# A change to a kernel

A Trainium2 kernel in raw Bass. Each change is traced through the code before it is run; then its result is given, and at the end why.

## The inputs

From the reference program:

~~~python
D_MODEL = 1024
BATCH = 1
SEQ = 256
DEPTH = 1
HEAD_DIM = 64
N_SWA_HEADS = 8
N_SWA_KV = 2
WINDOW = 128
BLOCK = 128
N_DSA_HEADS = 4
N_IDX_HEADS = 4
IDX_DIM = 64
TOPK_MAX = 256
N_MEM_HEADS = 4
MEM_LEN = 256
N_BRANCH = 3
D_FF = 4 * D_MODEL
ROPE_THETA = 10000.0
EPS = 1e-6
SWA_WIDTH = N_SWA_HEADS * HEAD_DIM
SWA_KV_WIDTH = N_SWA_KV * HEAD_DIM
DSA_WIDTH = N_DSA_HEADS * HEAD_DIM
MEM_WIDTH = N_MEM_HEADS * HEAD_DIM
IN_SPLITS = (SWA_WIDTH, SWA_KV_WIDTH, SWA_KV_WIDTH,
             DSA_WIDTH, HEAD_DIM, HEAD_DIM,
             N_IDX_HEADS * IDX_DIM, IDX_DIM, N_IDX_HEADS,
             MEM_WIDTH, N_BRANCH * D_MODEL)
D_IN = sum(IN_SPLITS)
DEPTH_2 = 2
N_A_LAYERS = DEPTH_2 // 2
N_B_LAYERS = DEPTH_2 - N_A_LAYERS
DN_ALPHA = (2.0 * DEPTH_2) ** 0.25
DN_BETA = (8.0 * DEPTH_2) ** -0.25
LN_EPS = 1e-5
FFN_DIM = int(math.ceil(8 * D_MODEL / 3 / 256)) * 256
SGU_HIDDEN = 4 * D_MODEL
SGU_HALF = SGU_HIDDEN // 2
SGU_GROUPS = 8
SGU_CHUNK = 128
N_HEADS = 16
def setup_inputs(seed=0):
    out = dict(first_inputs(seed))
    for name, value in second_inputs(seed + 1).items():
        if name != "x":
            out[name + "_2"] = value
    return out
def setup_inputs(seed=0):
    import zlib
    import numpy as np
    out = dict(_drawn_inputs(seed))
    spreads = {}
    factors = {'g_mix': 3.291,
     'b_gate': 8.0,
     'sinks': 23.624,
     'g_mem': 8.0,
     'g_mlp': 3.131,
     'g_final': 2.758,
     'rel_table_2': 4.062,
     'sgu_ln_g_2': 8.0,
     'sgu_ln_b_2': 51.02,
     'sgu_b_s_2': 4.737,
     'cmp_b1_2': 22.891}
    for name, (base, spread) in spreads.items():
        noise = np.random.default_rng([zlib.crc32(name.encode()), seed]).standard_normal(out[name].shape)
        drawn = base * np.exp(spread * noise) if base else spread * noise
        out[name] = jnp.asarray(drawn.astype(out[name].dtype))
    for name, factor in factors.items():
        out[name] = (out[name] * factor).astype(out[name].dtype)
    return out
~~~

## The kernel

This version passes the check below. Parts that the changes do not touch are left out, as marked.

~~~python
from contextlib import ExitStack
import numpy as np
import concourse.bass as bass
from concourse import mybir
F32 = mybir.dt.float32
I32 = mybir.dt.int32
BF16 = mybir.dt.bfloat16
F32R = mybir.dt.float32r
ACT = mybir.ActivationFunctionType
ALU = mybir.AluOpType
AX = mybir.AxisListType
P = 128
S = 256
NB = S // P
D = 1024
KT = D // P
HD = 64
UNIT = 2048
UC = UNIT // KT
# ... lines 20 to 29 left out
C_QS, C_KS, C_VS, C_QD, C_KD, C_VD, C_QI, C_KI, C_WI, C_QM, C_GATE = (
# ... lines 31 to 33 left out
LAST_WIDE = C_QM - 4 * UC
N_IDX = 4
TOPK = min(256, S // 4)
T_QS, T_KS, T_QD, T_KD, T_QI, T_KI, T_QM, N_QKT = 0, 4, 5, 7, 8, 10, 11, 13
N_TURN = T_QM
R_COLS = T_QM * P
MLP_CHUNKS = 4 * D // UC
FFN = 2816
FFN_CHUNKS = FFN // UC
# ... lines 43 to 68 left out
def plan_units():
    u = [("proj", i) for i in range(N_PROJ)] + [("memkv", i) for i in range(2)]
    u += [("gate", i) for i in range(12)]
# ... lines 72 to 80 left out
            out += [("w1", f, c), ("w3", f, c), ("w2", f, c - 1)]
        return out + [("w2", f, FFN_CHUNKS - 1)]
    u += ffn(0)
    u += [("sv", i) for i in range(8)] + [("su", i) for i in range(8)] + [("so", i) for i in range(8)]
    u += ffn(1)
    u += [("kv", i) for i in KV_ORDER]
    u += ffn(2)
    u += [("qg", 0)] + [("q", i) for i in range(4)] + [("wo", i) for i in range(4)]
# ... lines 89 to 94 stand in the diff
        ("G", 7, 1), ("V", 2), ("G", 8, 0), ("S", 3, 1), ("G", 8, 1), ("G", 9, 0), ("G", 9, 1), ("T", 3), ("G", 10, 0),
        ("V", 3), ("G", 10, 1), ("G", 11, 0), ("G", 11, 1)]
ACT1 = [("G", 1, 0), ("G", 1, 1), ("R", "gate", 4), ("G", 2, 0), ("E", 0), ("G", 2, 1), ("R", "gate", 5), ("G", 3, 0),
        ("T", 0), ("E", 1), ("G", 3, 1), ("R", "gate", 6), ("G", 4, 0), ("O", 0), ("G", 4, 1), ("T", 1), ("E", 2),
        ("R", "gate", 7), ("G", 5, 0), ("G", 5, 1), ("O", 1), ("R", "gate", 8), ("N", 2), ("G", 6, 0),
        ("G", 6, 1), ("T", 2), ("R", "gate", 9), ("G", 7, 0), ("G", 7, 1), ("O", 2), ("R", "gate", 10), ("G", 8, 0), ("E", 3),
        ("G", 8, 1), ("R", "gate", 11), ("G", 9, 0), ("G", 9, 1), ("T", 3), ("G", 10, 0), ("R", "pswa", 0), ("O", 3),
        ("G", 10, 1), ("R", "pswa", 1), ("G", 11, 0), ("G", 11, 1), ("R", "pdm", 0)]
def plan_tiles():
# ... lines 104 to 108 left out
    def shared_norm(n, tiles):
        return half_norm(n, 0) + [("n", n, 1, 0), tiles[0], ("n", n, 1, 1), tiles[1]]
# ... lines 111 to 117 left out
        out = []
        for s in steps:
            if s[0] == "G":
                out += [("g", 2 * s[1] + s[2])]
            elif s[0] == "T":
                out += [("T", s[1], p) for p in range(4)]
        return out
# ... lines 125 to 131 stand in the diff
    names += [("ma", 2, 0), ("hm", 0), ("hm", 1), ("rel",), ("ma", 2, 1)]
    names += [("ma", c, f) for c in range(3, MLP_CHUNKS) for f in range(2)]
    names += ffn(0)
    names += shared_norm(4, [("sv", 0, b) for b in range(NB)])
    names += [("sv", g, b) for g in range(1, 4) for b in range(NB)]
    names += [("su", i) for i in range(15)] + [("mix", i) for i in range(2)] + [("su", 15)]
    names += [("mix", i) for i in range(2, 16)]
# ... lines 139 to 154 left out
    held, out, turn = [0] * 8, {}, 0
    begun = {}
    for seq, name in enumerate(names):
        if name[0] == "n" and name[1] in (3, 4, 5, 6, 8) and name[2:] == (0, 0):
            f = {n: f for f, n in TOK.items()}.get(name[1])
            tiles = {4: ("sv", 0), 6: ("kv",)}.get(name[1], ("f", f, 0))
            for tile in (name, tiles + (0,), ("n", name[1], 0, 1), tiles + (1,)):
                begun[tile], turn = turn % 4, turn + 1
# ... lines 163 to 170 left out
        elif name[0] == "spread":
# ... lines 172 to 186 left out
        elif name in (("pt", N_PAIR - 2, 3), ("pt", N_PAIR - 1, 2)):
            bank, turn = (turn + 1) % 4, turn + 1
        elif name in (("ov", N_PAIR - 2), ("pt", N_PAIR - 1, 3)):
            bank, turn = (turn - 1) % 4, turn + 1
        else:
            bank, turn = turn % 4, turn + 1
# ... lines 193 to 209 left out
def plan_split_slots():
    slots, turn = [], 0
    for name in SPLIT_NAMES:
# ... lines 213 to 216 left out
        else:
            slots.append(turn % SPLIT)
            turn += 1
# ... lines 220 to 223 left out
def by_token(name):
    if name[0] in ("w1", "w3"):
        return name[1] in TOK and name[2] == 0
    return name[0] == "sv" or name[0] == "proj" and name[1] < WIDE_PROJ or name in (("mu", 0), ("mu", 1), ("kv", KV_ORDER[0]), ("kv", KV_ORDER[1]))
# ... lines 228 to 240 left out
def width(name):
    if name in (("proj", WIDE_PROJ - 2), ("proj", WIDE_PROJ - 1)):
        return 4 * LAST_WIDE
    return KT * (3 * NH if name == ("qg", 0) else UC)
# ... lines 245 to 272 left out
for _s in MIX1:
# ... lines 274 to 283 left out
def two_blocks(nc, t, out):
    ctx = ExitStack()
    with ctx:
# ... lines 287 to 306 left out
        gain_rows = sb("gain_rows", [P, 2, D])
        gain_bc, bias_bc = gain_rows[:, 0, :], gain_rows[:, 1, :]
# ... lines 309 to 316 left out
        with nc.sbuf_tensor("arena", [P, ARENA], F32) as arena:
# ... lines 318 to 333 left out
        mv = sb("mv", [P, NB, 2])
# ... lines 335 to 357 left out
        def take(at, *shape, of=None):
            n = int(np.prod(shape))
            a = (arena if of is None else of)[:, at[0]:at[0] + n]
# ... lines 361 to 367 left out
        prob_early = [a.rearrange("p (k s) -> p k s", k=8)
                      for a in (xn_flat, gain_rows[:].rearrange("p b d -> p (b d)"))]
        idx_tmp = xn_flat[:, 0:S]
        at = [0]
        mem_rows = gain_rows[:]
# ... lines 373 to 382 left out
        at = [2 * KT * S]
        rel_rows = take(at, NH)[0:33]
        onehot = take(at, N_REL)[0:33]
        rel_out = take(at, N_REL)
        rel_wide = take(at, P)[0:33]
        at = [2 * KT * S]
        proj = take(at, NB, C_GATE)
# ... lines 390 to 395 stand in the diff
        vm = take(at, NB, S)
        isc = take(at, NB, S)
        maskD = take(at, NB, S)
        def gate_tile(i):
            return gate_rest[:, i, :] if i < 6 else shared_rows[:, (i - 6) * S:(i - 5) * S]
        both_hT = (hT_hi, hT_lo)
        both_two = (two[:, 0], two[:, 1])
# ... lines 403 to 446 left out
        tile_done = sem("tile_done")
# ... lines 448 to 461 left out
        angle_ready, trig_ready = sem("angle_ready"), sem("trig_ready")
        roped_ready = sem("roped_ready")
# ... lines 464 to 488 left out
        dve_step, act_step, pool_step = sem("dve_step"), sem("act_step"), sem("pool_step")
# ... lines 490 to 494 left out
        def tile_copied(eng, name):
            eng.wait_ge(tile_read[TILES[name][0]], TILES[name][1] + 1)
# ... lines 497 to 518 left out
            def link(ins):
                ins.then_inc(step, 1)
                count[0] += 1
                eng.wait_ge(step, count[0])
# ... lines 523 to 525 left out
        def attention(n):
            tiles = []
            if n < 2:
                for h in range(8):
# ... lines 530 to 532 left out
                    tiles.append((qkT[part, T_QS + j, n * P:(n + 1) * P], qkT[part, T_KS, 0:w], w,
                                  mask_swa[:, S - w:S], 0.125, sinks[:, h:h + 1],
                                  [proj[:, k, C_VS + kv * HD:C_VS + (kv + 1) * HD] for k in range(n + 1)],
                                  64 * (h % 2), (h // 2) * P))
            else:
                for b in range(NB):
                    for h in (0, 2, 1, 3):
                        part = slice(64 * (h % 2), 64 * (h % 2) + 64)
                        qs = slice(b * P, (b + 1) * P)
                        o = (64 * (h % 2), (h // 2) * S + b * P)
                        if n == 2:
                            tiles.append((qkT[part, T_QM + h // 2, qs], kmT[part, h // 2, :], S, zeros[:, :], 0.125,
                                          GONE, [vm[:, k, h * HD:(h + 1) * HD] for k in range(NB)], *o))
                        else:
                            w = P * (b + 1)
                            tiles.append((qkT[part, T_QD + h // 2, qs], qkT[part, T_KD, 0:w], w, maskD[:, b, 0:w],
                                          0.125, GONE,
                                          [proj[:, k, C_VD:C_VD + HD] for k in range(b + 1)], *o))
            return tiles
# ... lines 552 to 572 left out
        def _(sp):
            def up(w, c0, n=UC):
                return w.rearrange("(k p) c -> p k c", p=P)[:, :, c0:c0 + n]
            def wide(w, c0, half, n=2 * UC):
# ... lines 577 to 585 left out
            def source(name):
                kind, i = name[0], name[-1]
                return {
                    "proj": lambda: wide(w_in, i // 2 * 2 * UC, i % 2, width(name) // 4) if i < WIDE_PROJ else up(w_in, C_QM),
                    "memkv": lambda: up(t["w_mem_kv"][0], i * UC),
                    "gate": lambda: up(w_in, C_GATE + i * UC),
                    "pswa": lambda: t["w_proj_swa"][0].rearrange("(k p) c -> p k c", p=P)[:, :, i * 512:(i + 1) * 512],
                    "wout": lambda: down(t["w_out"][0], i),
                    "mu": lambda: up(t["w_mlp_in"][0], i * UC) if i > 1 else wide(t["w_mlp_in"][0], 0, i),
                    "md": lambda: down(t["w_mlp_out"][0], i),
                    "w1": lambda: w1[name[1]][:, :, i * UC:(i + 1) * UC],
                    "w3": lambda: w3[name[1]][:, :, i * UC:(i + 1) * UC],
                    "w2": lambda: w2[name[1]][i],
                    "sv": lambda: wide(t["sgu_w_in_2"][0], SGU + i // 2 * 2 * UC, i % 2),
                    "su": lambda: up(t["sgu_w_in_2"][0], i * UC),
                    "so": lambda: down(t["sgu_w_out_2"][0], i),
                    "kv": lambda: up(t["kv_w_2"], i * UC),
                    "qg": lambda: up(t["nsa_w_qg_2"][0], D, 48),
                    "q": lambda: up(t["nsa_w_qg_2"][0], i * UC),
                    "wo": lambda: down(t["nsa_w_o_2"][0], i),
                }[kind]()
            def wide_pair(name):
                if name[0] == "kv":
                    return [(t["kv_w_2"], i * UC) for i in KV_ORDER[0:2]], KV_ORDER.index(name[1])
                f = name[1]
                return [(t[w][f // 2, f % 2], 0) for w in ("ffn_w1_2", "ffn_w3_2")], ("w1", "w3").index(name[0])
            def load(name):
# ... lines 613 to 621 left out
                if from_two_places(name):
                    pair, half = wide_pair(name)
                    for j, (w, c0) in enumerate(pair):
                        sp.dma_start(ring[:, u % SLOTS, :].rearrange("p (k c) -> p k c", k=4)[:, :, j * UC:(j + 1) * UC],
                                     wide(w, c0, half, UC)).then_inc(arrived[u % SLOTS], 16)
# ... lines 627 to 634 left out
            def load_loop(first, turns, sources, between=None):
                u, q = UNITS[first], SPLITS[first]
                load(first)
                if between:
                    between()
# ... lines 640 to 649 left out
            def column(w, c):
                return lambda i: w[:, :, bass.ds(sp.snap(i * (c[0] * UC) + c[1] * UC), UC)]
# ... lines 652 to 673 left out
            def load_piece(j):
                u, k0, k1 = PIECES[j]
                dst = ring[:, u, k0 * 2 * UC:k1 * 2 * UC].rearrange("p (k c) -> p k c", k=k1 - k0)
                sp.dma_start(dst, source(("proj", u))[:, k0:k1, :]).then_inc(arrived[u] if k1 == 4 else piece_in[j], 16)
# ... lines 678 to 687 left out
            load(("proj", 3))
# ... lines 689 to 691 left out
            for i in range(4, N_PROJ):
                load(("proj", i))
            sp.dma_start(memT, t["memT"]).then_inc(memT_in, 16)
            sp.dma_start(mem_rows, t["mem"][0].rearrange("(b p) d -> p b d", p=P)).then_inc(mem_in, 16)
            some("memkv", 2)
            some("gate", 12)
# ... lines 698 to 733 left out
        def _(pe):
# ... lines 735 to 753 left out
            def turn(o, a, n=P):
# ... lines 755 to 843 left out
            def first_units(n, units, tiles):
# ... lines 845 to 848 left out
                def lows_made(b, h):
                    tile_copied(pe, ("n", n, b, h))
                o = {}
                have(units[0])
                o[0] = open_tile(tiles[0])
# ... lines 854 to 867 left out
                o[1] = open_tile(tiles[1])
# ... lines 869 to 881 left out
            def turn_rows(n, b, h):
# ... lines 883 to 888 left out
                for k in range(4):
                    ins = turn(o[:, k * P:(k + 1) * P], rows[:, b, (h * 4 + k) * P:(h * 4 + k + 1) * P])
# ... lines 891 to 913 left out
            def some(u, b, w, a, ks=range(4), stop=False):
                return wide_products(o[b], ("proj", u), u % 2, b, w, a, ks, stop)
            def piece(j):
# ... lines 917 to 929 left out
                    some(u, b, 0, 1, ks)
                if last:
                    have(("proj", u))
                else:
                    pe.wait_ge(piece_lo, piece_at(j))
                for b in range(NB):
                    ins = some(u, b, 1, 0, ks, stop=u == 1)
# ... lines 937 to 947 stand in the diff
                    if u % 2:
                        ins.then_inc(tile_done, 1)
                owed[0] += 1
            def spread(i):
                pe.wait_ge(diag_ready, i + 1)
                place = open_tile(("spread", i))
                for b in range(NB):
                    ins = mm(place[:, b * P:(b + 1) * P], ones[:, :], diag[:, i, b, :], True, True)
                    settle(ins)
                ins.then_inc(tile_done, 1)
            pe.wait_ge(ones_made, 1)
            for j, (u, _, k1) in enumerate(PIECES):
# ... lines 960 to 967 stand in the diff
            have(("proj", WIDE_PROJ))
            for f in range(2):
                place = open_tile(("qm", f))
                up_T_split(place[:, 0:S], parts(("proj", WIDE_PROJ), KT), f * P, P).then_inc(tile_done, 1)
            owed[0] += 1
            pe.wait_ge(mem_lo, KT)
            have(("memkv", 0))
            for f in range(2):
                o = open_tile(("mk", f))
                up_T_split(o[:, 0:S], parts(("memkv", 0), KT), f * P, P, both_two).then_inc(tile_done, 1)
            owed[0] += 1
            spread(1)
            have(("memkv", 1))
            for b in range(NB):
                o = open_tile(("mv", b))
                up_tok_split(o[:, 0:S], parts(("memkv", 1), KT), S, b, both_two).then_inc(tile_done, 1)
            owed[0] += 1
            def gate(i, f):
                have(("gate", i))
                o = open_tile(("g", 2 * i + f))
                up_T_split(o[:, 0:S], parts(("gate", i), KT), f * P, P).then_inc(tile_done, 1)
# ... lines 989 to 1007 stand in the diff
                    pe.wait_ge(score_read[n % 3], n // 3)
                return score_banks[n % 3]
            def index_scores(half):
                tiles = [open_pair(("I", 2 * half + a)) for a in range(2)]
                for b in range(NB):
                    w = P * (b + 1)
                    for a in range(2):
                        part = slice(64 * a, 64 * a + 64)
                        ins = mm(tiles[a][:, b * S:b * S + w], qkT[part, T_QI + half, b * P:(b + 1) * P],
                                 qkT[part, T_KI, 0:w], True, True)
                        if b:
                            ins.then_inc(score_done, 1)
                        else:
                            settle(ins)
            def score_pairs(n, half):
                tiles = attention(n)
                pairs = both(n, half)
                o = [open_pair((n, p)) for p in pairs]
                for a in range(2):
                    for p, bank in zip(pairs, o):
                        q, k, w = tiles[2 * p + a][:3]
# ... lines 1029 to 1033 left out
            def turn_probs(n, p):
                tiles = attention(n)
# ... lines 1036 to 1040 left out
                for a in range(2):
                    for k in range(tiles[2 * p + a][2] // P):
                        ins = turn(o[:, (a * 2 + k) * P:(a * 2 + k + 1) * P],
# ... lines 1044 to 1046 left out
            def values(n, pairs):
                tiles = attention(n)
                if pairs[0] == 0 and n:
                    pe.wait_ge(o_read, n)
                for p in pairs:
                    tile_copied(pe, ("T", n, p))
                if len(pairs) == 1:
                    order = [(pairs[0], a, k) for k in range(n + 1) for a in range(2)]
                else:
                    order = [(p, a, k) for a in range(2) for k in range(tiles[2 * pairs[0]][2] // P) for p in pairs]
                for p, a, k in order:
                    _, _, w, _, _, _, v, part, col = tiles[2 * p + a]
# ... lines 1059 to 1065 left out
            def batch(step):
                what, n = step
                if what == "T":
                    for p in range(4):
                        turn_probs(n, p)
                elif n < 2:
                    for p in range(4):
                        values(n, (p,))
# ... lines 1074 to 1080 stand in the diff
                    score_pairs(*s[1:])
                elif s[0] == "G":
                    gate(*s[1:])
                else:
                    batch(s)
            pe.wait_ge(o_read, 4)
            for j in range(KT // 2):
                have(("pswa", j // 2))
# ... lines 1089 to 1104 left out
            def split_in_turn(first, k, i, tiles):
                q = SPLITS[first] + k
                pe.wait_ge(split_ready, i * BODY + (AHEAD + q + 1))
                return [r.rearrange("p (k c) -> p k c", k=tiles) for r in halves(q + BODY, UNIT)]
            def mlp(n):
                def turn_hidden(c):
                    for b in range(NB):
                        tile_copied(pe, ("m", b))
                    o = open_tile(("hm", c))
                    for ft in range(2):
                        for b in range(NB):
                            ins = turn(o[:, ft * S + b * P:ft * S + (b + 1) * P],
# ... lines 1117 to 1154 left out
                tile_copied(pe, ("rel",))
# ... lines 1156 to 1169 left out
            def ffn(f, between=None):
# ... lines 1171 to 1180 left out
                def first_by_features():
                    have(("w1", f, 0))
                    tiles = []
                    for ft in range(2):
                        tiles.append(open_tile(("f", f, 0, ft)))
                        up_T_split(tiles[ft][:, 0:S], parts(("w1", f, 0), KT), ft * P, P)
                    owed[0] += 1
                    between(0)
                    have(("w3", f, 0))
                    for ft in range(2):
                        up_T_split(tiles[ft][:, S:2 * S], parts(("w3", f, 0), KT), ft * P, P).then_inc(tile_done, 1)
                    owed[0] += 1
                    between(1)
                def turn_hidden():
                    for b in range(NB):
                        tile_copied(pe, ("f", f, 0, b))
                    o = open_tile(("ht", f))
                    for ft in range(2):
                        for b in range(NB):
                            ins = turn(o[:, ft * S + b * P:ft * S + (b + 1) * P], hid_tok[:, b, ft * P:(ft + 1) * P])
# ... lines 1201 to 1207 left out
                def chunk(c):
# ... lines 1209 to 1212 left out
                    elif c == 0:
                        between(2)
                    have(("w3", f, c + 1))
                    up_unit("a3", c + 1, parts(("w3", f, c + 1), KT))
                    if c == 0 and f not in TOK:
                        for m in range(2):
                            tile_copied(pe, ("ch", 1, m))
# ... lines 1220 to 1286 left out
            for s in KV_ORDER[2:]:
                have(("kv", s))
                tiles = [open_tile(("kT", s, f)) for f in range(2)]
                for f in range(2):
                    up_T_split(tiles[f][:, 0:S], parts(("kv", s), KT), f * P, P).then_inc(tile_done, 1)
# ... lines 1292 to 1304 left out
            def turn_compressed(s):
                tile_copied(pe, ("cr", s))
# ... lines 1307 to 1320 left out
            for m in range(2):
                tile_copied(pe, ("ch", 0, m))
# ... lines 1323 to 1329 left out
            for m in range(2):
                tile_copied(pe, ("ch", 1, m))
# ... lines 1332 to 1366 left out
            for b in range(NB):
                tile_copied(pe, ("n", 7, b, 0))
# ... lines 1369 to 1374 left out
            for b in range(NB):
                tile_copied(pe, ("n", 7, b, 1))
# ... lines 1377 to 1384 left out
            def gate_rows():
                tile_copied(pe, ("qg",))
                o = open_tile(("qt",))
                for b in range(NB):
                    ins = turn(o[:, b * 3 * NH:(b + 1) * 3 * NH], nsa_gT[:, b * P:(b + 1) * P], 3 * NH)
                    settle(ins)
                ins.then_inc(tile_done, 1)
            def pair_scores(i, b):
                if b == 0:
                    tile_copied(pe, ("q", i))
# ... lines 1395 to 1406 left out
            def compressed_scores(c):
                for i in range(4 * c, 4 * c + 4):
                    tile_copied(pe, ("q", i))
# ... lines 1410 to 1416 left out
            def compressed_probs(c):
                o = open_tile(("ct", c))
                pe.wait_ge(pc_ready, c + 1)
                for g in range(2):
                    for b in range(NB):
                        ins = turn(o[:, (g * NB + b) * P:(g * NB + b + 1) * P],
# ... lines 1423 to 1425 left out
            def pair_probs(i):
                for p in range(4):
                    o = open_tile(("pt", i, p))
                    pe.wait_ge(probs_ready, 4 * i + p + 1)
                    for br in range(2):
                        for k in range(p // 2 + 1):
                            ins = turn(o[:, (br * 2 + k) * P:(br * 2 + k + 1) * P],
# ... lines 1433 to 1435 left out
            def pair_values(i):
                tile_copied(pe, ("ct", i // 4))
                for p in range(4):
                    tile_copied(pe, ("pt", i, p))
                o = open_tile(("ov", i))
                g = i // 2
                heads = [o[64 * hh:64 * hh + 64, 0:S] for hh in range(2)]
                for hh in range(2):
                    r = (2 * i + hh) % 4
                    settle(mm(heads[hh], vc[:, g, r * HD:(r + 1) * HD], pcT[:, g, :], True, False))
                for br in range(2):
                    for hh in range(2):
                        mm(heads[hh][:, P:S], vv[:, br * NB + 1, g, :], probT[:, 2 + hh, br, 1, :], False, False)
                for br in range(2):
                    for hh in range(2):
                        ins = mm(heads[hh], vv[:, br * NB, g, :], probT[:, hh:4:2, br, 0, :], False, br == 1)
# ... lines 1452 to 1458 left out
            for name in (("kT", 2, 1), ("kT", 4, 1), ("kv", 1), ("ck",), ("cv",)):
                tile_copied(pe, name)
# ... lines 1461 to 1493 left out
            tile_copied(pe, ("ov", N_PAIR - 4))
# ... lines 1495 to 1506 left out
        def _(act):
            link = chained(act, act_step)
            act.dma_start(colv[:], t["cols"]).then_inc(cols_in, 16)
            act.dma_start(ring[:, 0, 0:2 * UC], t["w_in"][0][0:P, 0:2 * UC]).then_inc(piece_in[0], 16)
            def round_unit(name, i=None, offset=0):
                u, q = UNITS[name] + offset, SPLITS[name] + offset
                n = width(name)
                free = split_free(name) if i is None else i * BODY + (u - SPLIT + 1)
                act.wait_ge(arrived[u % SLOTS], (0 if i is None else i * (16 * BODY // SLOTS)) + arrival(u))
                if i is not None or free:
                    act.wait_ge(unit_used, free)
                if name == ("wout", 3):
                    act.wait_ge(unit_used, UNITS[("pdm", 1)] + 1)
                elif name == ("so", 7):
                    act.wait_ge(hid_ready, MLP_CHUNKS + FFN_CHUNKS + 8)
                act.activation(halves(q if i is None else q + BODY, n)[0], ring[:, u % SLOTS, 0:n],
                               ACT.Copy).then_inc(hi_ready, 1)
            def round_next(name, k):
                round_unit(ORDER[UNITS[name] + k])
            def deviation(n, b):
                act.wait_ge(var_ready, NB * n + b + 1)
                src = msq[:, b:b + 1] if n < 4 else mv[:, b, 1:2]
# ... lines 1529 to 1537 left out
            def scale_second_half(n):
# ... lines 1539 to 1543 left out
                link(act.activation(minus_mean[:], mv[:, 0, 0:1], ACT.Copy, scale=-1.0))
# ... lines 1545 to 1547 left out
            def shared_norm(n, between, following, then=None):
# ... lines 1549 to 1552 left out
                round_unit(between)
# ... lines 1554 to 1571 left out
            def round_piece(j):
                u, k0, k1 = PIECES[j]
                hi, _ = halves(u, UNIT)
                cols = slice(k0 * 2 * UC, k1 * 2 * UC)
                act.wait_ge(arrived[u] if k1 == 4 else piece_in[j], 16)
                act.activation(hi[:, cols], ring[:, u, cols], ACT.Copy).then_inc(hi_ready if k1 == 4 else piece_hi, 1)
            def copy_proj(g, b):
                n = width(("proj", 2 * g)) // 4
                act.wait_ge(diag_ready, 1)
                copy_streams(("p", g, b), proj[:, b, g * 2 * UC:g * 2 * UC + n], n, rstd[:, b:b + 1])
            def rows_deviation(n, b):
                act.wait_ge(mem_in if n else x_in[b], 16)
                act.activation(squares, (mem_rows if n else resid)[:, b, :], ACT.Square, scale=1.0 / 32.0,
                               accum_out=msq[:, b:b + 1]).then_inc(var_ready, 1)
                deviation(n, b)
            act.wait_ge(cols_in, 16)
            for j, (u, k0, k1) in enumerate(PIECES):
                if u < 2:
                    for k in range(4 * u + k0, 4 * u + k1):
                        if k in COLUMN_STARTS:
                            act.wait_ge(xT_in[COLUMN_STARTS.index(k)], 16)
                        round_columns(hT_hi, xT, k, V_GX, x_hi)
                round_piece(j)
            round_unit(("proj", 3))
# ... lines 1596 to 1610 stand in the diff
            ahead = ORDER[UNITS[("memkv", 0)]:]
            round_unit(ahead.pop(0))
            for b in range(NB):
                rows_deviation(1, b)
            for b in range(NB):
                copy_proj(2, b)
            round_unit(ahead.pop(0))
            act.wait_ge(h_scaled, 1)
            act.wait_ge(unit_used, UNITS[("proj", WIDE_PROJ)] + 1)
# ... lines 1620 to 1624 left out
            for b in range(NB):
                copy_streams(("mv", b), vm[:, b, :], S, rstd_mem[:, b:b + 1])
            round_unit(("gate", 2))
            def gate(i, f):
                f += 2 * i
                o = tile_ready(act, ("g", f))
                row = (f % 8) * N_VEC + V_BG + f // 8
                act.activation(in_order(gate_tile(f)), from_streams(o[:, 0:S]), ACT.Tanh, scale=0.5,
# ... lines 1633 to 1642 stand in the diff
                act.wait_ge(neg_ready, n + 1)
                if n < 2:
                    act.activation(sink_exp[:, m], sink_in[:, m], ACT.Exp)
                for k, tile in enumerate(attention(n)):
                    if (n, k) == (3, 4):
                        act.wait_ge(neg_ready, n + 2)
                    s = probs_of(n)[:, k, 0:tile[2]]
# ... lines 1650 to 1659 left out
            def copy_probs(n):
                tiles = attention(n)
                for p in range(4):
# ... lines 1663 to 1665 left out
                    w = tiles[2 * p][2]
# ... lines 1667 to 1674 left out
            for s in ACT1:
                if s[0] == "G":
                    gate(*s[1:])
# ... lines 1678 to 1727 left out
            def ffn(f, following, between=None):
                first = ("w1", f, 1)
                def silu(c, ft):
# ... lines 1731 to 1738 left out
                    else:
                        tile_copied(act, ("a1", f, c, ft))
# ... lines 1741 to 1758 left out
                else:
                    round_unit(first)
                    between(0)
                    silu(0, 0)
                    silu(0, 1)
                    between(1)
                    round_next(first, 1)
                    round_next(first, 2)
                    between(2)
# ... lines 1768 to 1793 left out
            def gelu_v(g, b):
                o = tile_ready(act, ("sv", g, b))
                act.activation(in_order(vtok[:, b, g * 2 * UC:(g + 1) * 2 * UC]), from_streams(o[:, :]),
# ... lines 1797 to 1806 left out
            for i in range(8):
# ... lines 1808 to 1811 left out
                if i == 1:
                    for b in range(NB):
                        act.wait_ge(sgu_var, b + 1)
                        act.activation(sd[:, b:b + 1], mv[:, b, 1:2], ACT.Sqrt, bias=eps[:, 1:2]).then_inc(sgu_sd, 1)
# ... lines 1816 to 1831 left out
            for s in KV_ORDER[2:]:
                for f in range(2):
                    copy_streams(("kT", s, f), keys(key_slot[s], 0)[:, f, :])
                tile_copied(act, ("kT", s, 1))
# ... lines 1836 to 1973 left out
            act.activation(minus_mean[:], mv[:, 1, 0:1], ACT.Copy, scale=-1.0).then_inc(mean_negated, 1)
# ... lines 1975 to 1982 left out
        def _(dve):
# ... lines 1984 to 2005 left out
            def low_unit(name, i=None, offset=0):
                u, q = UNITS[name] + offset, SPLITS[name] + offset
                dve.wait_ge(hi_ready, (0 if i is None else i * BODY) + (q + 1))
                if i is None and SPLIT_NAMES[q - 1] in BY_POOL:
                    dve.wait_ge(split_ready, AHEAD + q)
                n = width(name)
                hi, lo = halves(q if i is None else q + BODY, n)
                dve.tensor_tensor(lo, ring[:, u % SLOTS, 0:n], hi.bitcast(F32), ALU.subtract).then_inc(split_ready, 1)
            def low_next(name, k):
                low_unit(ORDER[UNITS[name] + k])
            def begin_low(name):
                u, q = UNITS[name], SPLITS[name]
                dve.wait_ge(hi_ready, q + 1)
                n = BEGUN_BY_DVE[name] * UC
# ... lines 2020 to 2024 left out
            def low_piece(j):
# ... lines 2026 to 2030 left out
                hi, lo = (r[:, k0 * 2 * UC:k1 * 2 * UC] for r in halves(u, UNIT))
                dve.tensor_tensor(lo, ring[:, u, k0 * 2 * UC:k1 * 2 * UC], hi.bitcast(F32), ALU.subtract
# ... lines 2033 to 2040 left out
            def factor_ready(i):
                o = tile_ready(dve, ("spread", i))
                link(dve.tensor_copy(factor[:, i, :], o[:, 0:S]))
                dve.sem_inc(frees(("spread", i)), 1)
            def by_spread(i, dst, name):
                o = tile_ready(dve, name)
                dve.tensor_tensor(in_order(dst), from_streams(o[:, 0:S]), in_order(factor[:, i, :]),
                                  ALU.mult).then_inc(frees(name), 1)
# ... lines 2049 to 2061 left out
            def statistics(n, b):
                ins = dve.bn_aggr(mv[:, b, :], stats[:, b, 0:2, :])
                if n < 4:
                    link(ins)
                    ins = dve.scalar_tensor_tensor(out=msq[:, b:b + 1], in0=mv[:, b, 0:1], scalar=mv[:, b, 0:1],
                                                   in1=mv[:, b, 1:2], op0=ALU.mult, op1=ALU.add)
# ... lines 2068 to 2070 left out
            def make_rows(n, b, h):
# ... lines 2072 to 2076 left out
                else:
                    if h == 0:
                        dve.wait_ge(var_ready, NB * n + b + 1)
                    link(dve.scalar_tensor_tensor(out=d, in0=r, scalar=mv[:, b, 0:1], in1=gain_bc[:, cols],
# ... lines 2081 to 2102 left out
            def shared_norm(n, between):
# ... lines 2104 to 2115 left out
                if n == 2:
                    low_unit(between)
                low_turned(n, 1, 1)
                if n != 2:
                    low_unit(between)
            dve.memset(ones[:], 1.0).then_inc(ones_made, 1)
            dve.wait_ge(cols_in, 16)
            half_bias = colv[:, 0:KT * N_VEC]
            dve.tensor_scalar(half_bias, half_bias, 0.5, None, ALU.mult).then_inc(cols_ready, 1)
            for j, (u, k0, k1) in enumerate(PIECES):
                if u < 2:
                    for k in range(4 * u + k0, 4 * u + k1):
                        dve.wait_ge(x_hi, k + 1)
                        low_columns(hT_hi, hT_lo, xT, k, V_GX, x_lo)
# ... lines 2130 to 2138 stand in the diff
                ins = dve.scalar_tensor_tensor(out=xT[:, k, :], in0=xT[:, k, :], scalar=colv[:, V_GX + k:V_GX + k + 1],
# ... lines 2140 to 2150 stand in the diff
                link(dve.tensor_tensor(tmp[3], x1, sin, ALU.mult))
                for half, (a, b, op) in enumerate(((0, 1, ALU.subtract), (2, 3, ALU.add))):
                    for h0, n, dst in places:
                        ins = dve.tensor_tensor(dst[:, :, :, half * 32:half * 32 + 32], tmp[a][:, :, h0:h0 + n, :],
                                                tmp[b][:, :, h0:h0 + n, :], op)
                return ins
# ... lines 2157 to 2188 stand in the diff
                    n = PAIRS[("I", h)]
                    dve.wait_ge(score_done, n + 1)
                    o = score_banks[n % 3]
                    for b in range(NB):
                        w = P * (b + 1)
                        s = isc[:, b, 0:w]
                        ins = dve.tensor_scalar(idx_tmp[:, 0:w] if h else s, o[:, b * S:b * S + w], 0.0,
# ... lines 2196 to 2214 left out
            def maxima(n, half):
                m = prob_place(n)
                if half == 0 and prob_held(n) is not None:
                    dve.wait_ge(tile_done, TILES[("T", prob_held(n), 3)][2] + 1)
                tiles = attention(n)
                for p in both(n, half):
# ... lines 2221 to 2223 left out
                    for a in range(2):
                        k = 2 * p + a
                        _, _, w, addend, scale, first = tiles[k][:6]
# ... lines 2227 to 2255 left out
                        ins.then_inc(prob_ready, 1)
            def low_out(n):
                dve.wait_ge(o_rounded, n + 1)
                hi, src = out_place(n, 0)
                lo, _ = out_place(n, 1)
                dve.tensor_tensor(lo, src, hi.bitcast(F32), ALU.subtract).then_inc(o_read, 1)
            dve.wait_ge(fills, 1)
# ... lines 2263 to 2269 stand in the diff
            maxima(0, 1)
            low_unit(("gate", 3))
            maxima(1, 0)
            normalize(0)
            low_unit(("gate", 4))
            maxima(1, 1)
            low_unit(("gate", 5))
# ... lines 2277 to 2280 left out
            low_unit(("gate", 6))
            select(0)
            normalize(2)
            low_unit(("gate", 7))
            low_out(1)
            low_unit(("gate", 8))
            select(1)
            maxima(3, 0)
            low_unit(("gate", 9))
            maxima(3, 1)
            low_unit(("gate", 10))
            low_out(2)
            normalize(3)
            low_unit(("gate", 11))
# ... lines 2295 to 2305 left out
            tile_copied(dve, ("g", 7))
# ... lines 2307 to 2312 left out
            tile_copied(dve, ("g", 23))
# ... lines 2314 to 2336 left out
            def mlp():
                first = ("mu", 1)
                def hidden(c, i=None):
                    t0, t2, t6 = (0, 0, 0) if i is None else (i * MLP_BODY, i * 2, i * BODY)
                    x = c % MLP_BODY
                    for f in range(2):
                        b, held, seq = TILES[("ma", c if i is None else MLP_BODY + c, f)]
                        if i is not None:
# ... lines 2345 to 2353 left out
                def last_hidden():
# ... lines 2355 to 2357 left out
                    for f in range(2):
# ... lines 2359 to 2362 left out
                        tile_copied(dve, name)
# ... lines 2364 to 2374 left out
                def low_hidden(c):
# ... lines 2376 to 2380 left out
                    tile_copied(dve, ("hm", c))
# ... lines 2382 to 2411 left out
            def ffn(f, following):
# ... lines 2413 to 2422 left out
                def low_hidden():
# ... lines 2424 to 2428 left out
                    tile_copied(dve, ("ht", f))
                    dve.sem_inc(hid_ready, 1)
                def add_tile(kind, c, ft, i=None):
                    b, held, seq = TILES[(kind, f, c if i is None else FFN_BODY + c, ft)]
                    t2, t8 = (0, 0) if i is None else (i * 2, i * 4 * FFN_BODY)
                    if i is not None:
# ... lines 2435 to 2455 left out
                def hidden(c, ft, i=None):
                    t4, t6 = (0, 0) if i is None else (i * 2 * FFN_BODY, i * BODY)
# ... lines 2458 to 2468 left out
                def first_hidden(ft):
# ... lines 2470 to 2477 left out
                    tile_copied(dve, ("f", f, 0, ft))
# ... lines 2479 to 2536 left out
            def v_stats(b):
                tile_copied(dve, ("sv", 3, b))
# ... lines 2539 to 2541 left out
                dve.bn_aggr(mv[:, b, :], stats[:, b, :, :]).then_inc(sgu_var, 1)
# ... lines 2543 to 2548 left out
            for b in range(NB):
                dve.wait_ge(sgu_sd, b + 1)
                link(dve.reciprocal(rstd[:, b:b + 1], sd[:, b:b + 1]))
                link(dve.tensor_scalar(vtok[:, b, :], vtok[:, b, :], mv[:, b, 0:1], rstd[:, b:b + 1],
# ... lines 2553 to 2560 left out
            def gated(i):
                if i >= MLP_BODY:
                    dve.wait_ge(unit_used, UNITS[("so", i - MLP_BODY)] + 1)
                for ft in (2 * i, 2 * i + 1):
                    tile_copied(dve, ("su", ft))
# ... lines 2566 to 2570 left out
                    tile_copied(dve, ("mix", ft))
# ... lines 2572 to 2593 left out
            for s in range(2):
                tile_copied(dve, ("kT", s, 1))
# ... lines 2596 to 2623 left out
            def pair_maxima(i, b):
                m = i % PROBS
                if b == 0 and pair_held(i) is not None:
# ... lines 2627 to 2636 left out
            def compressed_maxima(c):
# ... lines 2638 to 2645 left out
                tile_copied(dve, ("cs", c))
# ... lines 2647 to 2675 left out
            def low_attended(i):
# ... lines 2677 to 2680 left out
                tile_copied(dve, ("ov", i))
# ... lines 2682 to 2695 left out
            tile_copied(dve, ("qt",))
# ... lines 2697 to 2733 left out
            dve.bn_aggr(mv[:, 0, :], stats[:, 0, 0:2, :]).then_inc(var_ready, 1)
# ... lines 2735 to 2737 left out
            dve.scalar_tensor_tensor(out=last_shift[:, 0:1], in0=mv[:, 0, 0:1], scalar=-1.0, in1=rstd[:, 0:1],
                                     op0=ALU.mult, op1=ALU.mult).then_inc(last_scale, 1)
            def centre(b, h):
                cols = slice(h * 512, (h + 1) * 512)
                link(dve.scalar_tensor_tensor(out=resid[:, b, cols], in0=resid[:, b, cols], scalar=mv[:, b, 0:1],
# ... lines 2743 to 2753 left out
            dve.bn_aggr(mv[:, 1, :], stats[:, 1, 0:2, :]).then_inc(var_ready, 1)
# ... lines 2755 to 2763 left out
        def _(pool):
            link = chained(pool, pool_step)
            def rest_of_low(name):
                q, u = SPLITS[name], UNITS[name]
                n = BEGUN_BY_DVE[name] * UC
# ... lines 2769 to 2818 left out
            tile_copied(pool, ("rel",))
# ... lines 2820 to 2926 left out
~~~

## The check

Each version is built for the chip and then run in the instruction-level simulator with its race detector on. The run must end, and the outputs must be finite and agree with the reference within bounds. A version can fail by a data race, a semaphore race, a deadlock, NaN or inf, wrong values, a read of memory that it has not written, or a refusal by the build. The simulator fills memory that was never written with NaN and refuses most reads of bytes that still belong to an earlier tile.

## Change 1, to the kernel above

~~~diff
--- before.py
+++ after.py
@@ -89,6 +89,7 @@
     u += ffn(3)
     return u
 N_PAIR = NH // 2
+TURN_FIRST, TURN_LAST = (4, 5, 3), (0, 1, 2)
 MIX1 = [("I", 0), ("G", 1, 0), ("I", 1), ("G", 1, 1), ("S", 0, 0), ("G", 2, 0), ("S", 0, 1), ("G", 2, 1), ("S", 1, 0),
         ("G", 3, 0), ("S", 1, 1), ("T", 0), ("G", 3, 1), ("G", 4, 0), ("V", 0), ("S", 2, 0), ("G", 4, 1), ("S", 2, 1),
         ("T", 1), ("G", 5, 0), ("G", 5, 1), ("V", 1), ("S", 3, 0), ("G", 6, 0), ("G", 6, 1), ("T", 2), ("G", 7, 0),
@@ -125,7 +126,7 @@
     names += [("p", 0, b) for b in range(NB)] + [("spread", 0)] + [("p", 1, b) for b in range(NB)]
     names += [("p", 2, b) for b in range(NB)] + [("qm", f) for f in range(2)]
     names += [("mk", f) for f in range(2)] + [("spread", 1)] + [("mv", b) for b in range(NB)]
-    names += [("g", 0)] + [("turn", i) for i in range(-(-N_TURN // 2))] + [("g", 1)]
+    names += [("g", 0), ("g", 1)] + [("turn", i) for i in TURN_FIRST + TURN_LAST]
     names += mix(MIX1)
     names += [("mw", j) for j in range(KT // 2)] + [("mg", ft) for ft in range(KT)]
     names += shared_norm(2, [("m", 0), ("m", 1)])
@@ -390,6 +391,8 @@
         qkT = take(at, N_QKT, S)
         rope_tmp = qkT[:].rearrange("p a s -> p (a s)")[:, 0:4 * NB * 10 * 32].rearrange(
             "p (x b h e) -> p x b h e", x=4, b=NB, h=10)
+        rope_wide = gain_rows[:].rearrange("p b d -> p (b d)")[:, 0:3 * NB * 10 * 32].rearrange(
+            "p (x b h e) -> p x b h e", x=3, b=NB, h=10)
         memT = take([at[0]], KT, S)
         gate_rest = take(at, 6, S)
         kmT = take(at, 2, S)
@@ -937,11 +940,13 @@
                     if u == 1 and last:
                         ins.then_inc(tile_done, 1)
                 owed[0] += last
-            def whole(u):
+            def whole(u, between=None):
                 pe.wait_ge(hi_ready, u + 1)
                 for b in range(NB):
                     some(u, b, 0, 0)
                     some(u, b, 0, 1)
+                if between is not None:
+                    between()
                 have(("proj", u))
                 for b in range(NB):
                     ins = some(u, b, 1, 0, stop=u % 2 == 1)
@@ -960,8 +965,7 @@
                 if u == 2 and k1 < 4:
                     o = [open_tile(("p", 1, b)) for b in range(NB)]
                 piece(j)
-            spread(0)
-            whole(3)
+            whole(3, lambda: spread(0))
             o = [open_tile(("p", 2, b)) for b in range(NB)]
             whole(4)
             whole(5)
@@ -989,19 +993,17 @@
                 owed[0] += f
             pe.wait_ge(h_lo, 1)
             gate(0, 0)
-            pe.wait_ge(roped_ready, 1)
-            for i in range(-(-N_TURN // 2)):
+            gate(0, 1)
+            def turn_roped(tiles):
+                for i in tiles:
+                    turn_pair_of_tiles(i)
+            def turn_pair_of_tiles(i):
                 o = open_tile(("turn", i))
                 for j in range(2 * i, min(2 * i + 2, N_TURN)):
                     for b in range(NB):
                         ins = turn(o[:, ((j % 2) * NB + b) * P:((j % 2) * NB + b + 1) * P], roped[:, b, j * P:(j + 1) * P])
                         settle(ins)
                 ins.then_inc(tile_done, 1)
-            gate(0, 1)
-            for i in range(-(-N_TURN // 2)):
-                tile_copied(pe, ("turn", i))
-            for name in ("qm", "mk", "mv"):
-                tile_copied(pe, (name, 1))
             def open_pair(key):
                 n = PAIRS[key]
                 if n >= 3:
@@ -1074,7 +1076,19 @@
                 else:
                     for half in range(2):
                         values(n, both(n, half))
-            for s in MIX1:
+            pe.wait_ge(roped_ready, 1)
+            turn_roped(TURN_FIRST)
+            for i in TURN_FIRST[0:2]:
+                tile_copied(pe, ("turn", i))
+            index_scores(0)
+            pe.wait_ge(roped_ready, 2)
+            turn_roped(TURN_LAST)
+            for s in MIX1[1:]:
+                if s[0] == "S" and s[1:] == (0, 0):
+                    for i in TURN_FIRST[2:] + TURN_LAST:
+                        tile_copied(pe, ("turn", i))
+                    for name in ("qm", "mk", "mv"):
+                        tile_copied(pe, (name, 1))
                 if s[0] == "I":
                     index_scores(s[1])
                 elif s[0] == "S":
@@ -1596,15 +1610,15 @@
             act.wait_ge(angle_ready, 1)
             act.activation(trig[:], ang[:, 2:4], ACT.Sin).then_inc(trig_ready, 1)
             load_table(ACT.Sqrt)
-            for b in range(NB):
-                rows_deviation(0, b)
+            rows_deviation(0, 0)
             round_unit(("proj", 4))
+            rows_deviation(0, 1)
             for b in range(NB):
                 copy_proj(0, b)
             round_unit(("proj", 5))
+            round_unit(("proj", 6))
             for b in range(NB):
                 copy_proj(1, b)
-            round_unit(("proj", 6))
             act.wait_ge(memT_in, 16)
             for k in range(KT):
                 round_columns(two[:, 0], memT, k, V_GM, mem_hi)
@@ -1633,10 +1647,10 @@
                                bias=colv[:, row:row + 1]).then_inc(frees(("g", f)), 1)
             act.wait_ge(cols_ready, 1)
             gate(0, 0)
-            for i in range(-(-N_TURN // 2)):
+            gate(0, 1)
+            for i in TURN_FIRST + TURN_LAST:
                 n = min(2, N_TURN - 2 * i)
                 copy_tile(("turn", i), qkT[:, 2 * i:2 * i + n, :].rearrange("p a s -> p (a s)"), n * S)
-            gate(0, 1)
             round_unit(("gate", 3))
             def exps(n):
                 m = prob_place(n)
@@ -2130,9 +2144,9 @@
                 low_piece(j)
             angles()
             low_unit(("proj", 3))
+            low_unit(("proj", 4))
             dve.wait_ge(ident_made, 1)
             rows_factor(0)
-            low_unit(("proj", 4))
             factor_ready(0)
             dve.wait_ge(x_lo, KT)
             for k in range(KT):
@@ -2140,11 +2154,15 @@
                                                in1=factor[:, 0, :], op0=ALU.mult, op1=ALU.mult)
             ins.then_inc(h_scaled, 1)
             low_unit(("proj", 5))
+            low_unit(("proj", 6))
             def rope(c0, nh, places):
                 v = proj[:, :, c0:c0 + nh * HD].rearrange("p b (h e) -> p b h e", e=HD)
                 x1, x2 = v[:, :, :, 0:32], v[:, :, :, 32:64]
                 sin, cos = (trig[:, i].unsqueeze(2).to_broadcast([P, NB, nh, 32]) for i in range(2))
-                tmp = [rope_tmp[:, i, :, 0:nh, :] for i in range(4)]
+                if nh == 10:
+                    tmp = [rope_wide[:, i] for i in range(3)] + [rope_tmp[:, 0, :, 0:nh, :]]
+                else:
+                    tmp = [rope_tmp[:, i, :, 0:nh, :] for i in range(4)]
                 dve.tensor_tensor(tmp[0], x1, cos, ALU.mult)
                 dve.tensor_tensor(tmp[1], x2, sin, ALU.mult)
                 dve.tensor_tensor(tmp[2], x2, cos, ALU.mult)
@@ -2157,32 +2175,34 @@
             def heads(tile, n):
                 return roped[:, :, tile * P:tile * P + n * HD].rearrange("p b (h e) -> p b h e", e=HD)
             qs = roped[:, :, 0:4 * P].rearrange("p b (j v e) -> p b j v e", j=4, v=2)
-            dve.wait_ge(trig_ready, 1)
-            for b in range(NB):
-                tile_copied(dve, ("p", (C_VS - 1) // (2 * UC), b))
-            link(rope(C_QS, 10, [(0, 4, qs[:, :, :, 0, :]), (4, 4, qs[:, :, :, 1, :]), (8, 2, heads(T_KS, 2))]))
-            low_unit(("proj", 6))
             for k in range(KT):
                 dve.wait_ge(mem_hi, k + 1)
                 low_columns(two[:, 0], two[:, 1], memT, k, V_GM, mem_lo)
             low_unit(("memkv", 0))
             rows_factor(1)
-            low_unit(("memkv", 1))
+            for f in range(2):
+                by_spread(0, qkT[:, T_QM + f, :], ("qm", f))
+            dve.wait_ge(trig_ready, 1)
             for b in range(NB):
                 tile_copied(dve, ("p", (C_VD - 1) // (2 * UC), b))
             kd = heads(T_KD, 2)
             link(rope(C_QD, 5, [(0, 4, heads(T_QD, 4)), (4, 1, kd[:, :, 0:1]), (4, 1, kd[:, :, 1:2])]))
+            low_unit(("memkv", 1))
+            factor_ready(1)
             for f in range(2):
-                by_spread(0, qkT[:, T_QM + f, :], ("qm", f))
+                by_spread(1, kmT[:, f, :], ("mk", f))
             dve.wait_ge(h_hi, 1)
             dve.tensor_tensor(hT_lo.rearrange("p k s -> p (k s)"), xn_flat, hT_hi.rearrange("p k s -> p (k s)").bitcast(F32),
                               ALU.subtract).then_inc(h_lo, 1)
             low_unit(("gate", 0))
             ki = heads(T_KI, 2)
             rope(C_QI, 5, [(0, 4, heads(T_QI, 4)), (4, 1, ki[:, :, 0:1]), (4, 1, ki[:, :, 1:2])]).then_inc(roped_ready, 1)
-            factor_ready(1)
-            for f in range(2):
-                by_spread(1, kmT[:, f, :], ("mk", f))
+            low_unit(("gate", 1))
+            dve.wait_ge(roped_ready, 1)
+            for b in range(NB):
+                tile_copied(dve, ("p", (C_VS - 1) // (2 * UC), b))
+            rope(C_QS, 10, [(0, 4, qs[:, :, :, 0, :]), (4, 4, qs[:, :, :, 1, :]), (8, 2, heads(T_KS, 2))]).then_inc(roped_ready, 1)
+            dve.wait_ge(roped_ready, 2)
             link(dve.tensor_scalar(wsc[:], proj[:, :, C_WI:C_WI + N_IDX], N_IDX ** -0.5 * HD ** -0.5, None, ALU.mult))
             def index():
                 for h in range(N_IDX):
@@ -2263,7 +2283,6 @@
             dve.wait_ge(sink_ld, 16)
             dve.wait_ge(const_in, 16)
             dve.wait_ge(unit_used, UNITS[("memkv", 1)] + 1)
-            low_unit(("gate", 1))
             low_unit(("gate", 2))
             index()
             maxima(0, 0)
~~~

### Trace

**Step 1. Hunks, in order.**
- `TURN_FIRST, TURN_LAST = (4, 5, 3), (0, 1, 2)`: order of turn tiles.
- `plan_tiles`: g0, g1, then turns 4, 5, 3, 0, 1, 2.
- `rope_wide`: view of `gain_rows`, 3·2·10·32 = 1920 of 2048 floats.
- `whole(u, between)`: a call between the high and low products. `whole(3, lambda: spread(0))`.
- PE: `gate(0, 1)` moves before the turns; waits on turn, qm, mk, mv move.
- PE: three turns, `index_scores(0)`, `roped_ready` 2, three turns, `MIX1[1:]`.
- ACT: proj 4 between the two row deviations; proj 6 before `copy_proj(1)`; gate and turn copies reordered.
- DVE: low units 4, 6, memkv 1 and gate 1 move; ropes run QD, QI, QS; `by_spread` calls move.

**Step 2. Tile order.** Does `tile_done` rise in plan order? In `whole(3)` the spread increments before the second half's `if u % 2: ins.then_inc(tile_done, 1)`, so the order is p0, p0, spread 0, p1, p1, as in the names. Then PE does g0, g1, turns 4, 5, 3, scores 0 (counted on `score_done`), turns 0, 1, 2, then G 1 0. ACT copies g0, g1, then the same turn order. Six turns cover `N_TURN` = 11: turn 5 holds tile 10 alone. The plan, PE and ACT agree.

**Step 3. Spread inside an open accumulation.** Could `spread(0)` clear p1's bits by its start flag? p1 is opened at u == 2, and the old `spread(0)` also ran with p1 holding unit 2's sums, before `whole(3)`. Its bank rule is in left-out lines, but the plan's place for it keeps its position and sequence. The overlap is not new.

**Step 4. Deadlock at the start.** `spread(0)` waits `diag_ready` 1, from `rows_factor(0)`, which now follows `low_unit(("proj", 4))`. That needs ACT's proj 4, issued before `rows_deviation(0, 1)`. Proj 4's split slot must be free of an earlier unit, but not unit 3 as long as there are two or more slots. Unit 3's high part is rounded, its low made first. `copy_proj(0)` needs p0 and `diag_ready`; proj 5 and 6 follow. Could proj 6 need `copy_proj(1)`? Even if unit 4 must be used first, p2's opening does not need p1 copied. No cycle appears.

**Step 5. Deadlock in the middle.** DVE: low 5, low 6, memT lows, low memkv 0, `rows_factor(1)`, qm, p2 wait, QD rope, low memkv 1, `factor_ready(1)`. ACT does proj 6, memT, memkv 0, row deviations, `copy_proj(2)`, memkv 1: each precedes DVE's need. PE: qm needs low 6; mk needs low memkv 0 and p2's copy; `spread(1)` needs `rows_factor(1)`; mv needs qm read by `by_spread(0, …)`, which waits on nothing after mv. `factor_ready(1)` needs spread 1, which PE issues before memkv 1. Then `h_hi` needs `h_scaled` and proj 6 used, settled by mk's matmuls. All advance.

**Step 6. Deadlock at the end.** `roped_ready` 2 needs low gate 1, whose rounding precedes the printed `round_unit(("gate", 2))`, ahead of ACT's gates and turns. Old PE ran six turns, hence ACT copies after gate 2's rounding, before `gate(0, 1)`; that rounding therefore cannot need gate 0 released. ACT's turns 0, 1, 2 then wait only on DVE work that does not wait on them. `index_scores(1)` has pairs 2 and 3; pair 3 waits `score_read` from `index()` h = 0, reached after low gate 2. It closes.

**Step 7. QD rope against its source.** Does `tile_copied(dve, ("p", (C_VD - 1) // (2 * UC), b))` cover QD? Columns: QS 0–511, KS to 639, VS to 767, QD 768–1023, KD 1024–1087. (C_VD − 1)//512 = 1087//512 = 2, yet QD lies in group 1, whose explicit wait now comes later, before QS. ACT runs `copy_proj(1)` before `copy_proj(2)`, and the Trainium skill's PSUM page calls the ScalarE queue strict FIFO. FIFO issue alone is weaker than completion; p2's reader increments after later copies of the same engine, and the kernel leans on that already: `link` on `tmp[3]` alone covers `tmp[0]` to `tmp[2]`. Between them ACT also has proj waits, `mem_hi` rounding and two deviations waiting on `var_ready`, so group 1's copies are long drained: `deviation(1, b)` waits on an ACT activation issued after them. QI (1152–1471) is wholly in group 2.

**Step 8. `trig_ready`.** Its wait moved above the QD rope, the first reader now. ACT makes it before everything else here.

**Step 9. `rope_wide` in `gain_rows`.** Earlier contents: `mem_rows`, loaded by DMA and read by `rows_deviation(1, b)`. `rows_factor(1)` needs those deviations and precedes the QS rope; `factor_ready(1)` also needs `diag_ready` 2. Later user: `prob_early[1]`, written from maxima and exps, after DVE's own `dve.wait_ge(roped_ready, 2)`. Shapes: `rope_wide[:, i]` is [P, 2, 10, 32], as `x1`. No partition offset differs. Nothing overlaps in time.

**Step 10. `rope_tmp` against turned tiles.** Five-head ropes touch qkT columns up to 2400, tiles 0–9; T_QM = 11 is clear, so early `by_spread(0, …)` is safe. QD ends with `link`, QI with `roped_ready`, awaited by DVE and PE. QS uses only `rope_tmp[:, 0]`, columns 0–639, tiles 0–2. Meanwhile ACT copies turns 4, 5, 3 into tiles 8–9, 10, 6–7. Disjoint. Turns 0, 1, 2 (tiles 0–5) follow `roped_ready` 2.

**Step 11. Data of the early turns.** Turn 4 is QI, 5 KI, 3 tiles 6–7 (QD second half, KD): all roped before `roped_ready` 1. Turn 2 needs KS (4) and QD (5), after 2.

**Step 12. `index_scores`.** Reads tiles 8, 9 and 10; PE waits turns 4 and 5. The score banks for pairs 0–2 have no wait, as `n < 3`. If a spread or mv tile had used one, spread 1 is read before `roped_ready` 1, and ACT's mv copies precede its turn 4 copy. The moved waits stand before `("S", 0, 0)`, the first reader of QS, kmT and vm.

**Step 13. memT and gate tiles.** memT covers gate_rest and kmT. `by_spread(1, kmT…)` follows all `mem_hi` waits and DVE's lows; gate tiles follow `h_lo`. The `unit_used` memkv 1 wait no longer precedes low gate 1, but that writes a split slot ACT already checked, via `hi_ready`; `index()` keeps the wait. Where `roped`, `trig` and Pool's fills lie is left out.

**Step 14. Weighing.** No printed line gives a fault. The riskiest access is the QD rope's read of group 1, closed by ACT's copy order with `copy_proj(2)` and the deviation waits between. Next is `rope_wide` over `mem_rows`, closed by `rows_factor(1)`. A pass is forecast, with some doubt over hidden aliases of `roped`.

Verdict before the run: it passes the check (chance of passing: 77 in 100).

### Result

The version passed the check. It also gave the right result on a Trainium2 chip.

## Why change 1 passed

A near version failed with a data race:

~~~text
RaceCondition: Single-core race (core 0)
WRITE(arena) without proper synchronization with prior op WRITE(arena) which is DVE instruction #92, but this WRITE is only synchronized with DVE instructions through #87.
Prior Instruction I-9575 : DVE TensorTensor out=[dt.float32@arena_set+9480:[[14496, 128], [1, 640]]] in=[dt.float32@arena_set+4096:[[14496, 128], [1732, 2], [64, 10], [1, 32]], dt.float32@trig_set:[[128, 128], [32, 2], [0, 10], [1, 32]]] op=AluOpType.mult  update:S[dve_step]++1
[cut]
~~~

From that version to this one:

~~~diff
--- before.py
+++ after.py
@@ -392,4 +392,6 @@
         rope_tmp = qkT[:].rearrange("p a s -> p (a s)")[:, 0:4 * NB * 10 * 32].rearrange(
             "p (x b h e) -> p x b h e", x=4, b=NB, h=10)
+        rope_wide = gain_rows[:].rearrange("p b d -> p (b d)")[:, 0:3 * NB * 10 * 32].rearrange(
+            "p (x b h e) -> p x b h e", x=3, b=NB, h=10)
         memT = take([at[0]], KT, S)
         gate_rest = take(at, 6, S)
@@ -2158,5 +2160,8 @@
                 x1, x2 = v[:, :, :, 0:32], v[:, :, :, 32:64]
                 sin, cos = (trig[:, i].unsqueeze(2).to_broadcast([P, NB, nh, 32]) for i in range(2))
-                tmp = [rope_tmp[:, i, :, 0:nh, :] for i in range(4)]
+                if nh == 10:
+                    tmp = [rope_wide[:, i] for i in range(3)] + [rope_tmp[:, 0, :, 0:nh, :]]
+                else:
+                    tmp = [rope_tmp[:, i, :, 0:nh, :] for i in range(4)]
                 dve.tensor_tensor(tmp[0], x1, cos, ALU.mult)
                 dve.tensor_tensor(tmp[1], x2, sin, ALU.mult)
~~~

The danger is the ten-head QS rope, which now runs after the first increment of `roped_ready`, while PE and ACT already turn tiles 8, 9, 10, 6 and 7 into `qkT`. Its scratch, `rope_tmp`, lies in `qkT`.

The near version's message names DVE #92: a write of 640 columns at arena 9480, reading ten heads from 4096. `qkT` starts at 4096 + 2 × 1732 = 7560, so this is `tmp[3]`, `qkT` columns 1920 to 2559: the second half of tile 7, and tiles 8 and 9. The second write is cut from the message. It is likely ACT's copy of turn 4 (tiles 8 and 9) or turn 3 (tiles 6 and 7). It is ordered only through DVE #87. After the QI rope's last instruction come gate 1's low and four products, so #92 as the fourth product makes #87 that QI instruction, the one that raises `roped_ready` to 1.

Here `[rope_wide[:, i] for i in range(3)] + [rope_tmp[:, 0, :, 0:nh, :]]` keeps the rope to `qkT` columns 0 to 639, tiles 0 to 2, which are turned after `pe.wait_ge(roped_ready, 2)`. The code and the message give the rule: scratch must not overlap tiles that a lower count releases, unless its write is synchronized with the engines that use those tiles.

The trace in hindsight. Step 10 decided it: `rope_tmp[:, 0]` is tiles 0 to 2, while turns 4, 5 and 3 write tiles 8 to 9, 10 and 6 to 7. Step 9 closed the other half, `rope_wide` over `mem_rows`. No step's conclusion is found false, but at least two details are. Step 7 puts proj waits between the two copies, though `round_unit(("proj", 6))` now precedes `copy_proj(1)`; the memT rounding and the deviations still lie between. Step 12 calls `("S", 0, 0)` the first reader of `kmT` and `vm`, but it reads only QS and KS; `attention(2)` is the first to name `kmT` and `vm`, so the waits are only earlier than those two need. The last step ranked the QD read and `rope_wide` as riskiest; the near version broke at step 10's overlap instead. Steps 3, 4, 5 and 12 rested partly on left-out bank and slot lines. Step 13 left the place of `roped`, `trig` and the fills open. The passing run settles these for the simulator, and the chip run gave the right result.

To carry over. When an operation is moved behind a semaphore count that already releases consumers, compute the column range of each scratch operand it writes and check it against what those consumers read or write before the next count.
